# YOCO-style trunk: retention, memory attention and dilated attention over shared keys and values

A Trainium2 kernel in Tile, and a series of changes to it. Each change is traced through the code, then its result is given.

The kernel runs two residual blocks over 256 tokens of width 2048, with fp32 operands split into a high and a low part so that two or three matmuls stand for one product. `dense_cols` and `dense` stream weights through `wraw` and `wspl`, accumulate in PSUM and evict through the Scalar and Vector engines. Attention and normalisation are generators in `pending`, advanced by `step()` between matmuls, while six `strassen` generators in `woven` build the shared values during the key projections. SBUF tiles come from shared tags such as `big` with 30 slots, and PSUM holds `acc0`, `acc1`, `acc2` and two `att` banks. Tracked tile dependencies and slot releases order the engines.

## The inputs

The reference program's inputs, by name, type and shape:

~~~text
x: float32 [1, 256, 2048]
mem: float32 [1, 256, 2048]
norm_a: float32 [1, 2048]
w_in_a: float32 [1, 2048, 8192]
w_out_a: float32 [1, 3072, 2048]
norm_b: float32 [1, 2048]
w_in_b: float32 [1, 2048, 10240]
w_out_b: float32 [1, 3072, 2048]
w_mem_kv: float32 [2, 2048, 2048]
mem_norm_g: float32 [2048]
kv_norm_g: float32 [2048]
w_kv: float32 [2048, 12288]
final_norm_g: float32 [2048]
~~~

## The kernel

This version passes the check below.

~~~python
from collections import deque
from contextlib import ExitStack
import concourse.bass as bass
import concourse.tile as tile
from concourse import mybir
from concourse._compat import with_exitstack
from concourse.masks import make_identity
F32 = mybir.dt.float32
F32R = mybir.dt.float32r
AF = mybir.ActivationFunctionType
ALU = mybir.AluOpType
AX = mybir.AxisListType
P = 128
D = 2048
S = 256
KT = D // P
EPS = 1e-6
ISQ = float(128.0) ** -0.5
AHEAD = 100
RAW = 6
BIG = 30
SPL = 5
@with_exitstack
def yoco_trunk_kernel(
    ctx: ExitStack,
    tc: tile.TileContext,
    x, xt, memt,
    w_ac, w_ar, w_oa, w_b, w_ob, w_mk, w_mv, w_kc, w_vs,
    g_a, g_b, g_mem, g_kv, g_f,
    rope, decay, mask, out,
):
    nc = tc.nc
    pe, act, dve, pool, sp = nc.tensor, nc.scalar, nc.vector, nc.gpsimd, nc.sync
    const = ctx.enter_context(tc.tile_pool(name="const", bufs=1))
    big = ctx.enter_context(tc.tile_pool(name="big", bufs=BIG))
    wraw = ctx.enter_context(tc.tile_pool(name="wraw", bufs=RAW))
    wspl = ctx.enter_context(tc.tile_pool(name="wspl", bufs=SPL))
    tmp = ctx.enter_context(tc.tile_pool(name="tmp", bufs=2))
    small = ctx.enter_context(tc.tile_pool(name="small", bufs=4))
    psum = ctx.enter_context(tc.tile_pool(name="psum", bufs=1, space=bass.MemoryType.PSUM))
    dram = ctx.enter_context(tc.tile_pool(name="dram", bufs=1, space=bass.MemoryType.DRAM))
    turns = {"acc": 0, "att": 0, "spill": 0}
    woven = deque()
    def big_tile(dt=F32):
        return big.tile([P, 4, 256], dt, name="big")
    def big_pair():
        return big_tile(F32R), big_tile(F32R)
    def cols_pair():
        return [big.tile([P, 2, 2, S], F32R, name="big") for _ in range(2)]
    def xh(part, a):
        return part[a // 2][:, a % 2, 0, :]
    def xl(part, a):
        return part[a // 2][:, a % 2, 1, :]
    def xhl(part, a):
        return part[a // 2][:, a % 2].rearrange("p h s -> p (h s)")
    def flat(t):
        return t.rearrange("p a b -> p (a b)")
    def rows(t):
        return flat(t).rearrange("p (t c) -> p t c", t=2)
    def half(t, i):
        return flat(t)[:, i * 512:(i + 1) * 512]
    def two(ps):
        return ps.rearrange("p (a b) -> p a b", a=2)
    def twice(b):
        return b.unsqueeze(1).to_broadcast([P, 2, S])
    def acc_tile(name=None):
        if name is None:
            name = ("acc0", "acc1")[0 if woven else turns["acc"] % 2]
            turns["acc"] += 1
        return psum.tile([P, 2, 2, S], F32, name=name)
    def bank():
        turns["att"] += 1
        if not woven and turns["att"] % 3 == 0:
            return acc_tile("acc2")[:, 0].rearrange("p h s -> p (h s)")
        return psum.tile([P, 512], F32, name="att", bufs=2)
    def split(hi, lo, src):
        act.copy(hi, src)
        dve.tensor_tensor(lo, src, hi.bitcast(F32), ALU.subtract)
    def mm3(o, ah, al, bh, bl, first, last):
        pe.matmul(o, lhsT=ah, rhs=bh, start=first, stop=False, skip_group_check=True)
        pe.matmul(o, lhsT=ah, rhs=bl, start=False, stop=False, skip_group_check=True)
        pe.matmul(o, lhsT=al, rhs=bh, start=False, stop=last, skip_group_check=True)
    pending = deque()
    def step():
        while pending:
            try:
                next(pending[0])
                return
            except StopIteration:
                pending.popleft()
    def drain():
        while pending:
            step()
    def weave(n=1):
        for _ in range(n):
            while woven:
                try:
                    next(woven[0])
                    break
                except StopIteration:
                    woven.popleft()
    gain = const.tile([P, 4, KT], F32, name="gain")
    GA, GB, GM, GK = range(4)
    act.dma_start(out=gain[:, GM, :], in_=g_mem)
    warm = small.tile([P, 2], F32, name="warm", bufs=1)
    dve.memset(warm, 0.0)
    act.activation(warm, warm, AF.Tanh)
    ones = const.tile([P, P], F32, name="ones")
    dve.memset(ones, 1.0)
    warm_ps = bank()
    for _ in range(10):
        pe.matmul(warm_ps[:, 0:P], lhsT=ones, rhs=ones, start=True, stop=True)
    ident = const.tile([P, P], F32, name="ident")
    make_identity(nc, ident)
    mhalf = const.tile([P, 2], F32, name="mhalf")
    dve.memset(mhalf, -0.5)
    for i, g in ((GA, g_a), (GB, g_b), (GK, g_kv)):
        pool.dma_start(out=gain[:, i, :], in_=g)
    rope_t = const.tile([P, 2, S], F32, name="rope_t")
    pool.dma_start(out=rope_t, in_=rope)
    mask_t = const.tile([P, 2, 512], F32, name="mask_t")
    pool.dma_start(out=mask_t, in_=mask)
    class Norm:
        def __init__(self, name):
            self.name = name
            self.n = 0
        def add(self, src):
            for i in range(src.shape[-1] // 512):
                sq = tmp.tile([P, 512], F32, name="sm")
                act.activation(sq, src[:, i * 512:(i + 1) * 512], AF.Square)
                for a in range(2):
                    sv = sq[:, a * S:(a + 1) * S]
                    if self.n == 0:
                        self.sq = const.tile([P, S], F32, name="sqsum")
                        dve.tensor_copy(self.sq, sv)
                    else:
                        dve.tensor_tensor(self.sq, self.sq, sv, ALU.add)
                    self.n += 1
                yield
        def finish(self):
            for _ in range(4):
                yield
            ps = bank()
            for t in range(2):
                pe.matmul(ps[:, t:t + 1], lhsT=self.sq[:, t * P:(t + 1) * P], rhs=ones[:, 0:1],
                          start=(t == 0), stop=(t == 1), skip_group_check=True)
            self.rstd(ps[:, 0:2])
            for _ in range(3):
                yield
            self.spread()
        def rstd(self, ss):
            self.r = const.tile([P, 2], F32, name=f"r_{self.name}")
            dve.tensor_scalar(self.r, ss, 1.0 / D, EPS, ALU.mult, ALU.add)
            pool.tensor_tensor(self.r, self.r, mhalf, ALU.pow)
        def spread(self):
            ps = bank()
            for t in range(2):
                dg = tmp.tile([P, 512], F32, name="p")[:, 0:P]
                dve.tensor_scalar(dg, ident, self.r[:, t:t + 1], None, ALU.mult)
                pe.matmul(ps[:, t * P:(t + 1) * P], lhsT=ones, rhs=dg, start=(t == 0), stop=(t == 1), skip_group_check=True)
            self.b = const.tile([P, S], F32, name="nb", bufs=2)
            act.copy(self.b, ps[:, 0:S])
        def factors(self):
            nm = self.name
            self.bh = const.tile([P, S], F32, name="nbh")
            dve.tensor_scalar(self.bh, self.b, 0.5, None, ALU.mult)
            for f, v in (("hr", 0.5), ("sc", 1.0 / 16.0), ("nsc", -1.0 / 16.0), ("nsd", -ISQ)):
                o = const.tile([P, 2], F32, name=f"{f}_{nm}")
                dve.tensor_scalar(o, self.r, v, None, ALU.mult)
                setattr(self, f, o)
    class SplitCols:
        def __init__(self, src, g):
            self.src, self.g, self.raw, self.parts = src, g, {}, {}
        def load(self, i):
            if i not in self.raw:
                self.raw[i] = big_tile()
                sp.dma_start(out=self.raw[i], in_=self.src[:, i])
            return self.raw[i]
        def halves(self, i):
            if i not in self.parts:
                rv = self.load(i)
                self.parts[i] = part = cols_pair()
                for a in range(4):
                    gs = gain[:, self.g, 4 * i + a:4 * i + a + 1]
                    act.activation(xh(part, a), rv[:, a, :], AF.Copy, scale=gs)
                    dve.scalar_tensor_tensor(xl(part, a), rv[:, a, :], gs, xh(part, a).bitcast(F32), ALU.mult, ALU.subtract)
                    yield
        def __getitem__(self, i):
            for _ in self.halves(i):
                pass
            return self.parts[i]
    class SplitMix:
        def __init__(self):
            self.m, self.parts = {}, {}
        def tile(self, j):
            self.m[j] = big_tile()
            return self.m[j]
        def halves(self, j):
            if j not in self.parts:
                self.parts[j] = part = cols_pair()
                for i in range(2):
                    split(part[i][:, :, 0, :], part[i][:, :, 1, :], self.m[j][:, 2 * i:2 * i + 2, :])
                    yield
        def __getitem__(self, j):
            for _ in self.halves(j):
                pass
            return self.parts[j]
    def split_weights(raw, g, k0, n, wh, wl):
        with tc.high_priority(AHEAD):
            if g is None:
                split(wh, wl, raw)
                return
            w = 1024 // n
            for i in range(n):
                cs = slice(i * w, (i + 1) * w)
                gs = gain[:, g, k0 + i:k0 + i + 1]
                act.activation(wh[:, cs], raw[:, cs], AF.Copy, scale=gs)
                dve.scalar_tensor_tensor(wl[:, cs], raw[:, cs], gs, wh[:, cs].bitcast(F32), ALU.mult, ALU.subtract)
    def weights(src, g, k0, n, keep=False):
        raw = wraw.tile([P, 1024], F32, name="raw")
        sp.dma_start(out=raw, in_=src)
        if keep:
            wh, wl = flat(big_tile(F32R)), flat(big_tile(F32R))
        else:
            wh = wspl.tile([P, 1024], F32R, name="wh")
            wl = wspl.tile([P, 1024], F32R, name="wl")
        split_weights(raw, g, k0, n, wh, wl)
        w = 1024 // n
        return [(wh[:, i * w:(i + 1) * w], wl[:, i * w:(i + 1) * w]) for i in range(n)]
    def dense_cols_first(xs, xsrc, w, evict):
        ps = [acc_tile(), acc_tile()]
        for j in range(4):
            xs.raw[j] = big_tile()
            raw = [wraw.tile([P, 1024], F32, name="raw") for _ in range(2)]
            for a in range(4):
                cs = slice(a * S, (a + 1) * S)
                us = slice((a % 2) * 512, (a % 2) * 512 + 512)
                sp.dma_start(out=xs.raw[j][:, a, :], in_=xsrc[:, j, a, :])
                sp.dma_start(out=raw[a // 2][:, us].rearrange("p (i c) -> p i c", i=2), in_=w[0, :, j, :, cs].rearrange("i p c -> p i c"))
            halves = xs.halves(j)
            for u in range(2):
                wt = wspl.tile([P, 1024], F32R, name="wh")
                lt = wspl.tile([P, 1024], F32R, name="wl")
                for b in range(2):
                    a = 2 * u + b
                    us = slice(b * 512, (b + 1) * 512)
                    next(halves, None)
                    split(wt[:, us], lt[:, us], raw[u][:, us])
                    wh, wl = wt[:, us], lt[:, us]
                    part = xs.parts[j]
                    first, last = j == 0 and a == 0, j == 3 and a == 3
                    for ct in range(4):
                        c2 = slice(ct * P, (ct + 1) * P)
                        o = ps[ct // 2][:, ct % 2]
                        pe.matmul(o.rearrange("p h s -> p (h s)"), lhsT=wh[:, c2], rhs=xhl(part, a),
                                  start=first, stop=False, skip_group_check=True)
                        pe.matmul(o[:, 0, :], lhsT=wl[:, c2], rhs=xh(part, a), start=False, stop=last, skip_group_check=True)
            for _ in halves:
                pass
        for i in range(2):
            evict(i, ps[i])
    def dense_cols(xs, w, c, evict, g=None):
        for i in range(2):
            ps = acc_tile()
            for j in range(4):
                part = xs[j]
                for a, (wh, wl) in enumerate(weights(w[c, i, j], g, 4 * j, 4)):
                    first, last = j == 0 and a == 0, j == 3 and a == 3
                    for ct in range(2):
                        cs = slice(ct * P, (ct + 1) * P)
                        pe.matmul(ps[:, ct].rearrange("p h s -> p (h s)"), lhsT=wh[:, cs], rhs=xhl(part, a),
                                  start=first, stop=False, skip_group_check=True)
                        pe.matmul(ps[:, ct, 0, :], lhsT=wl[:, cs], rhs=xh(part, a),
                                  start=False, stop=last, skip_group_check=True)
                    if a % 2:
                        step()
                weave((2, 2, 1, 0)[j])
            if woven:
                with tc.high_priority(2 * AHEAD):
                    evict(i, ps)
                weave(3)
            else:
                evict(i, ps)
    def combine(raw, out):
        for jj in range(2):
            x11, x21 = raw[jj][:, :, 0:P], raw[jj][:, :, P:S]
            x12, x22 = raw[jj + 2][:, :, 0:P], raw[jj + 2][:, :, P:S]
            last = {}
            for name, u, v in ((5, x21, x22), (7, x21, x11), (6, x11, 5), (3, x12, 6)):
                d = tmp.tile([P, 4, P], F32, name=("sm", "p")[name % 2 if name != 5 else 0])
                dve.tensor_tensor(d, u, last.get(v) if isinstance(v, int) else v, ALU.subtract)
                last[name] = d
                t = big.tile([P, 2, 4, P], F32R, name="big")
                split(t[:, 0], t[:, 1], d)
                out[name, jj] = t
                yield
    def strassen(parts, comb, w, done, banks=[]):
        if not banks:
            t1, t2 = acc_tile("acc1"), acc_tile("acc2")
            banks.extend(t[:, i].rearrange("p h s -> p (h s)") for t in (t1, t2) for i in range(2))
        def own(kh, t):
            return lambda kt: (xh(parts[2 * kh + kt // 4], kt % 4)[:, t * P:(t + 1) * P], xl(parts[2 * kh + kt // 4], kt % 4)[:, t * P:(t + 1) * P])
        def com(n):
            return lambda kt: (comb[n, kt // 4][:, 0, kt % 4, :], comb[n, kt // 4][:, 1, kt % 4, :])
        def load(q, d):
            t = wraw.tile([P, 1024], F32, name="raw")
            sp.dma_start(out=t, in_=w[q, d])
            return t
        def ahead(f, *args):
            with tc.high_priority(AHEAD):
                f(*args)
        def product(ps, src, x, d, start, stop):
            wh = wspl.tile([P, 1024], F32R, name="wh")
            wl = wspl.tile([P, 1024], F32R, name="wl")
            ahead(split, wh, wl, src)
            for i in range(2):
                h, l = x(2 * d + i)
                cs = slice(i * 512, (i + 1) * 512)
                first, last = start and i == 0, stop and i == 1
                pe.matmul(ps, lhsT=h, rhs=wh[:, cs], start=first, stop=False, skip_group_check=True)
                pe.matmul(ps, lhsT=h, rhs=wl[:, cs], start=False, stop=False, skip_group_check=True)
                pe.matmul(ps, lhsT=l, rhs=wh[:, cs], start=False, stop=last, skip_group_check=True)
        b0, b1, b2, b3 = banks
        banks[:3] = [b2, b0, b1]
        keep = []
        o1, o2 = rows(big_tile()), rows(big_tile())
        for d in range(4):
            w11, w12, w22 = (load(q, d) for q in range(3))
            s1, s2 = flat(big_tile()), flat(big_tile())
            ahead(dve.tensor_tensor, s1, w11, w12, ALU.add)
            ahead(dve.tensor_tensor, w12, w12, w22, ALU.add)
            ahead(dve.tensor_tensor, s2, s1, w22, ALU.add)
            keep.append(s2)
            f, l = d == 0, d == 3
            product(b0, w12, com(7), d, f, l)
            if l:
                with tc.high_priority(2 * AHEAD):
                    c7 = tmp.tile([P, 512], F32, name="p12")
                    act.copy(c7, b0)
            yield
            product(b1, s1, com(5), d, f, l)
            if l:
                with tc.high_priority(2 * AHEAD):
                    c5 = tmp.tile([P, 512], F32, name="p")
                    act.copy(c5, b1)
            yield
            product(b2, w22, com(3), d, f, l)
            yield
            product(b3, w11, own(0, 0), d, f, l)
            if l:
                with tc.high_priority(2 * AHEAD):
                    dve.tensor_tensor(c5, c5, b3, ALU.subtract)
                    dve.tensor_tensor(o1[:, 1, :], b3, c7, ALU.subtract)
                    dve.tensor_tensor(o2[:, 0, :], b2, c5, ALU.add)
                    dve.tensor_tensor(o2[:, 1, :], c7, c5, ALU.add)
            yield
        for d in range(4):
            w21, s2 = load(3, d), keep[d]
            f, l = d == 0, d == 3
            product(b0, s2, com(6), d, f, l)
            if l:
                with tc.high_priority(2 * AHEAD):
                    for o, op in ((o2[:, 0, :], ALU.add), (o2[:, 1, :], ALU.add), (o1[:, 1, :], ALU.subtract)):
                        dve.tensor_tensor(o, o, b0, op)
            yield
            ahead(dve.tensor_tensor, s2, s2, w21, ALU.add)
            product(b1, s2, own(1, 1), d, f, l)
            if l:
                with tc.high_priority(2 * AHEAD):
                    dve.tensor_tensor(o1[:, 1, :], o1[:, 1, :], b1, ALU.add)
            yield
            product(b3, w21, own(1, 0), d, False, l)
            if l:
                with tc.high_priority(2 * AHEAD):
                    act.copy(o1[:, 0, :], b3)
                    done(o1, o2)
            yield
    def dense(xs, w, c, g=None, order=(0, 1, 2, 3), both=None, after=None):
        pt = acc_tile().rearrange("p t h s -> p t (h s)")
        ps = [pt[:, t, :] for t in range(2)]
        n = 4 * len(order)
        k = 0
        late = []
        def row_part(t, part, a, wh, wl, first, last):
            ts = slice(t * P, (t + 1) * P)
            pe.matmul(ps[t], lhsT=xh(part, a)[:, ts], rhs=wh, start=first, stop=False)
            pe.matmul(ps[t], lhsT=xh(part, a)[:, ts], rhs=wl, start=False, stop=False)
            pe.matmul(ps[t], lhsT=xl(part, a)[:, ts], rhs=wh, start=False, stop=last)
        for j in order:
            if len(order) > 4 and j == order[-1]:
                drain()
            part = xs[j]
            for u in range(2):
                keep = both is not None and k >= both
                for a, (wh, wl) in enumerate(weights(w[c, j, u], g, 4 * j + 2 * u, 2, keep), 2 * u):
                    first, last = k == 0, k == n - 1
                    k += 1
                    row_part(0, part, a, wh, wl, first, last)
                    if keep:
                        late.append((1, part, a, wh, wl, first, last))
                    else:
                        row_part(1, part, a, wh, wl, first, last)
                    step()
                    if len(order) > 4 and k % 2 == 0:
                        step()
        if after is not None:
            after(ps[0])
        for args in late:
            row_part(*args)
        return ps
    def fold(out, ps, f=1.0):
        if f == 1.0:
            act.copy(two(out), ps[:, :, 1, :])
            dve.tensor_tensor(two(out), ps[:, :, 0, :], two(out), ALU.add)
        else:
            act.activation(two(out), ps[:, :, 1, :], AF.Copy, scale=f)
            dve.scalar_tensor_tensor(two(out), ps[:, :, 0, :], f, two(out), ALU.mult, ALU.add)
    def cols_plain(*job):
        o = big_tile()
        dense_cols(*job[:3], lambda i, ps: fold(half(o, i), ps), *job[3:])
        return o
    def cols_plain2(*job):
        h, l = big_pair()
        def evict(i, ps):
            s_ = tmp.tile([P, 512], F32, name="sm")
            fold(s_, ps)
            split(half(h, i), half(l, i), s_)
        dense_cols(*job[:3], evict, *job[3:])
        return h, l
    def cols_scaled(b, *job):
        o = big_tile()
        def evict(i, ps):
            fold(half(o, i), ps)
            if b is not None:
                scale_half(o, i, b)
        dense_cols(*job[:3], evict, *job[3:])
        return o
    def scale_half(o, i, b):
        dve.tensor_tensor(two(half(o, i)), two(half(o, i)), twice(b), ALU.mult)
    def split_big(o):
        h, l = big_pair()
        split(flat(h), flat(l), flat(o))
        return h, l
    def rows_scaled(ps, r):
        o = rows(big_tile())
        for t in range(2):
            act.activation(o[:, t, :], ps[t], AF.Copy, scale=r[:, t:t + 1])
        return o
    def rows_scaled2(ps, r):
        h, l = big_pair()
        h, l = rows(h), rows(l)
        for t in range(2):
            act.activation(h[:, t, :], ps[t], AF.Copy, scale=r[:, t:t + 1])
            dve.scalar_tensor_tensor(l[:, t, :], ps[t], r[:, t:t + 1], h[:, t, :].bitcast(F32), ALU.mult, ALU.subtract)
        return h, l
    def gate_rows(ps, hr):
        o = rows(big_tile())
        for t in range(2):
            act.activation(o[:, t, :], ps[t], AF.Tanh, scale=hr[:, t:t + 1])
            dve.scalar_tensor_tensor(o[:, t, :], o[:, t, :], 1.0, ps[t], ALU.add, ALU.mult)
        return o
    def gate_cols(bh, *job):
        o = big_tile()
        def evict(i, ps):
            hv = half(o, i)
            fold(hv, ps, 0.5 if bh is None else 1.0)
            if bh is not None:
                dve.tensor_tensor(two(hv), two(hv), twice(bh), ALU.mult)
            th = tmp.tile([P, 512], F32, name="sm")
            act.activation(th, hv, AF.Tanh)
            dve.scalar_tensor_tensor(hv, th, 1.0, hv, ALU.add, ALU.mult)
        dense_cols(*job[:3], evict, *job[3:])
        return o
    def rotary(cosr, sinr, *job):
        h, l = big_pair()
        def evict(i, ps):
            z = tmp.tile([P, 512], F32, name="p12")
            fold(z, ps)
            s_ = two(z)
            a = tmp.tile([P, 2, S], F32, name="p")
            b = tmp.tile([P, 2, S], F32, name="sm")
            dve.tensor_tensor(a, s_, twice(cosr), ALU.mult)
            dve.tensor_tensor(b[0:64], s_[64:128], twice(sinr)[64:128], ALU.mult)
            dve.tensor_tensor(b[64:128], s_[0:64], twice(sinr)[0:64], ALU.mult)
            dve.tensor_tensor(flat(a), flat(a), flat(b), ALU.add)
            split(half(h, i), half(l, i), flat(a))
        dense_cols(*job[:3], evict, *job[3:])
        return h, l
    def mem_attention(q, k, v, gt, nrm, m):
        ph, pl = big_pair()
        ps_p = {}
        def scores(t):
            ts = slice(t * P, (t + 1) * P)
            ps = bank()
            for hd in range(2):
                for dt in range(2):
                    i = 2 * hd + dt
                    mm3(ps[:, hd * S:(hd + 1) * S], q[0][:, i, ts], q[1][:, i, ts], k[0][:, i, :], k[1][:, i, :], i == 0, i == 3)
            mx = small.tile([P, 2], F32, name="mx")
            dve.reduce_max(mx, two(ps), AX.X)
            nm = small.tile([P, 2], F32, name="nm")
            dve.tensor_scalar(nm, mx, nrm.nsc[:, t:t + 1], None, ALU.mult)
            p = tmp.tile([P, 512], F32, name="p")
            ls = small.tile([P, 2], F32, name="ls")
            for hd in range(2):
                act.activation(p[:, hd * S:(hd + 1) * S], ps[:, hd * S:(hd + 1) * S], AF.Exp,
                               bias=nm[:, hd:hd + 1], scale=nrm.sc[:, t:t + 1], accum_out=ls[:, hd:hd + 1])
            rl = small.tile([P, 2], F32, name="rl")
            dve.reciprocal(rl, ls)
            for hd in range(2):
                hs = slice(hd * S, (hd + 1) * S)
                dve.tensor_scalar(p[:, hs], p[:, hs], rl[:, hd:hd + 1], None, ALU.mult)
            ps_p[t] = p
        def turn(t):
            pt = bank()
            for i in range(4):
                pe.transpose(pt[:, i * P:(i + 1) * P], ps_p[t][:, i * P:(i + 1) * P], ident)
            pv = pt.rearrange("p (a b) -> p a b", a=4)
            ts = slice(t * P, (t + 1) * P)
            split(ph[:, :, ts], pl[:, :, ts], pv)
        def mixed(hd):
            po = bank()
            for dt in range(2):
                cs = slice(hd * S + dt * P, hd * S + (dt + 1) * P)
                for mt in range(2):
                    mm3(po[:, dt * S:(dt + 1) * S], v[0][:, mt, cs], v[1][:, mt, cs], ph[:, 2 * hd + mt, :], pl[:, 2 * hd + mt, :],
                        dt == 0 and mt == 0, dt == 1 and mt == 1)
            dve.tensor_tensor(half(m, hd), po, half(gt, hd), ALU.mult)
        scores(0)
        yield
        scores(1)
        yield
        yield
        turn(0)
        yield
        turn(1)
        yield
        yield
        mixed(0)
        yield
        mixed(1)
        yield
    def retention(h0, u, q, k, v, gt, hr, m):
        sd, mx = {}, {}
        def scores(i):
            dc = tmp.tile([P, 512], F32, name="sm")
            sp.dma_start(out=dc, in_=decay[h0 + i])
            ps = bank()
            for kt in range(2):
                ks = slice(kt * P, (kt + 1) * P)
                mm3(ps[:, kt * S:(kt + 1) * S], k[0][:, u + i, ks], k[1][:, u + i, ks], q[0][:, u + i, :], q[1][:, u + i, :], kt == 0, kt == 1)
            s = tmp.tile([P, 512], F32, name="p")
            dve.tensor_tensor(s, ps, dc, ALU.mult)
            sh = tmp.tile([P, 2, S], F32R, name="ph")
            sl = tmp.tile([P, 2, S], F32R, name="pl")
            split(flat(sh), flat(sl), s)
            sd[i] = (sh, sl)
        def values(i):
            sh, sl = sd[i]
            es = slice(i * S, (i + 1) * S)
            po = bank()
            for t in range(2):
                ts = slice(t * P, (t + 1) * P)
                for kt in range(2):
                    mm3(po[:, t * S:(t + 1) * S], sh[:, kt, ts], sl[:, kt, ts], v[0][:, kt, es], v[1][:, kt, es],
                        t == 0 and kt == 0, t == 1 and kt == 1)
            sq = small.tile([P, 2], F32, name="sq")
            junk = tmp.tile([P, 512], F32, name="sm")
            for t in range(2):
                act.activation(junk[:, t * S:(t + 1) * S], po[:, t * S:(t + 1) * S], AF.Square, accum_out=sq[:, t:t + 1])
            cf = small.tile([P, 2], F32, name="cf")
            dve.tensor_scalar(cf, sq, 1.0 / 256.0, EPS, ALU.mult, ALU.add)
            pool.tensor_tensor(cf, cf, mhalf[:, 0:2], ALU.pow)
            dve.tensor_tensor(cf, cf, hr, ALU.mult)
            mx[i] = tmp.tile([P, 512], F32, name="p12")
            for t in range(2):
                dve.scalar_tensor_tensor(mx[i][:, t * S:(t + 1) * S], po[:, t * S:(t + 1) * S], cf[:, t:t + 1], gt[:, t, es],
                                         ALU.mult, ALU.mult)
        def turn(i):
            ps = bank()
            for dt in range(2):
                for t in range(2):
                    pe.transpose(ps[:, dt * S + t * P:dt * S + (t + 1) * P], mx[i][:, t * S + dt * P:t * S + (dt + 1) * P], ident)
            act.copy(half(m, i), ps)
        scores(0)
        yield
        scores(1)
        yield
        yield
        values(0)
        yield
        values(1)
        yield
        yield
        turn(0)
        yield
        turn(1)
        yield
    def dilated(q, k, v, gt, nsd, m):
        ps_p, pt_ = {}, {}
        def scores(hd, t):
            ts = slice(t * P, (t + 1) * P)
            ps = bank()
            mm3(ps[:, 0:S], q[0][0][:, hd, ts], q[0][1][:, hd, ts], k[0][0][:, hd, :], k[0][1][:, hd, :], True, False)
            for i in (1, 2):
                pe.matmul(ps[:, P + i * P:2 * P + i * P], lhsT=q[i][:, hd, ts], rhs=k[i][:, hd, ts],
                          start=False, stop=(i == 2), skip_group_check=True)
            sm = tmp.tile([P, 512], F32, name="sm")
            mn = small.tile([P, 1], F32, name="mn")
            dve.tensor_tensor_reduce(out=sm, in0=ps, in1=mask_t[:, t, :], scale=nsd[:, t:t + 1], scalar=3.0e38,
                                     op0=ALU.add, op1=ALU.min, accum_out=mn)
            p = tmp.tile([P, 512], F32, name="p")
            ls = small.tile([P, 1], F32, name="ls1")
            act.activation(p, sm, AF.Exp, bias=mn, scale=-1.0, accum_out=ls)
            rl = small.tile([P, 1], F32, name="rl1")
            dve.reciprocal(rl, ls)
            dve.tensor_scalar(p, p, rl, None, ALU.mult)
            ps_p[hd, t] = p
        def turn(hd, t):
            ts = slice(t * P, (t + 1) * P)
            if t == 0:
                pt_[hd] = (tmp.tile([P, 2, S], F32R, name="ph"), tmp.tile([P, 2, S], F32R, name="pl"),
                           tmp.tile([P, 2, S], F32, name="p12"))
            ph, pl, p12 = pt_[hd]
            pt = bank()
            for i in range(4):
                pe.transpose(pt[:, i * P:(i + 1) * P], ps_p[hd, t][:, i * P:(i + 1) * P], ident)
            pv = pt.rearrange("p (a b) -> p a b", a=4)
            split(ph[:, :, ts], pl[:, :, ts], pv[:, 0:2, :])
            act.copy(p12[:, :, ts], pv[:, 2:4, :])
        def mixed(hd):
            hs = slice(hd * P, (hd + 1) * P)
            ph, pl, p12 = pt_[hd]
            po = bank()[:, 0:S]
            for kt in range(2):
                mm3(po, v[0][0][:, kt, hs], v[0][1][:, kt, hs], ph[:, kt, :], pl[:, kt, :], kt == 0, False)
            for i in (1, 2):
                for t in range(2):
                    ts = slice(t * P, (t + 1) * P)
                    pe.matmul(po[:, ts], lhsT=v[i][:, t, hs], rhs=p12[:, i - 1, ts], start=False, stop=(i == 2 and t == 1),
                              skip_group_check=True)
            dve.tensor_tensor(m[:, hd, :], po, gt[:, hd, :], ALU.mult)
        units = [(hd, t) for hd in range(4) for t in range(2)]
        for n in range(len(units) + 4):
            if n < len(units):
                scores(*units[n])
                yield
            if 0 <= n - 1 < len(units):
                hd, t = units[n - 1]
                turn(hd, t)
                yield
            if n >= 3 and n % 2 == 1 and (n - 3) // 2 < 4:
                mixed((n - 3) // 2)
                yield
    def turn_cols(xr, yt):
        for i in range(2):
            ps = bank()
            for ct in range(2):
                for t in range(2):
                    cs = slice((2 * i + ct) * P, (2 * i + ct + 1) * P)
                    pe.transpose(ps[:, ct * S + t * P:ct * S + (t + 1) * P], xr[:, t, cs], ident)
            act.copy(half(yt, i), ps)
            yield
    class Scaled:
        def __init__(self, g):
            self.g, self.src, self.raw, self.parts, self.gens = g, {}, {}, {}, {}
        def start(self, j):
            self.gens[j] = self.make(j)
            return self.gens[j]
        def make(self, j):
            self.raw[j] = big_tile()
            self.parts[j] = part = cols_pair()
            for i in range(2):
                for a in (2 * i, 2 * i + 1):
                    gs = gain[:, self.g, 4 * j + a:4 * j + a + 1]
                    dve.tensor_scalar(self.raw[j][:, a, :], self.src[j][:, a, :], gs, None, ALU.mult)
                split(part[i][:, :, 0, :], part[i][:, :, 1, :], self.raw[j][:, 2 * i:2 * i + 2, :])
                yield
        def __getitem__(self, j):
            for _ in self.gens[j]:
                pass
            return self.parts[j]
    def spill(t):
        d = dram.tile([P, 1024], F32, name=f"spill{turns['spill']}")
        turns["spill"] += 1
        pool.dma_start(out=d, in_=t)
        return d
    def fetch(d):
        t = big_tile()
        pool.dma_start(out=flat(t), in_=d)
        return t
    n_m, n_x = Norm("m"), Norm("x")
    ms = SplitCols(memt, GM)
    xs = SplitCols(xt, GA)
    def stats_m():
        for i in range(4):
            yield from n_m.add(flat(ms.raw[i]))
        yield from n_m.finish()
        yield
        for i in range(2):
            scale_half(mk0, i, n_m.b)
            yield
        mk_a.append(split_big(mk0))
        yield
    def stats_x():
        for i in range(4):
            yield from n_x.add(flat(xs.raw[i]))
        yield from n_x.finish()
        yield
        n_x.factors()
        dve.tensor_tensor(cosr, cosr, n_x.b, ALU.mult)
        dve.tensor_tensor(sinr, sinr, n_x.b, ALU.mult)
        yield
        for i in range(4):
            yield from xs.halves(i)
    mk_a = []
    cosr, sinr = rope_t[:, 0, :], rope_t[:, 1, :]
    mk0 = big_tile()
    dense_cols_first(ms, memt, w_mk[0, 0:1], lambda i, ps: fold(half(mk0, i), ps))
    pending.append(stats_m())
    mk1 = cols_scaled(None, ms, w_mk[0], 1)
    drain()
    for i in range(2):
        scale_half(mk1, i, n_m.b)
    mk_a.append(split_big(mk1))
    def load_x():
        for i in range(4):
            xs.load(i)
            for _ in range(4):
                yield
    pending.append(load_x())
    pending.append(stats_x())
    mv_a = [rows_scaled2(dense(ms, w_mv[0], c), n_m.r) for c in range(2)]
    drain()
    mix = SplitMix()
    for c in range(2):
        mq = cols_plain2(xs, w_ac, 4 + c)
        gm = gate_cols(n_x.bh, xs, w_ac, 6 + c)
        pending.append(mem_attention(mq, mk_a[c], mv_a[c], gm, n_x, mix.tile(4 + c)))
        pending.append(mix.halves(4 + c))
    for hg in range(2):
        qT = rotary(cosr, sinr, xs, w_ac, hg)
        kT = rotary(cosr, sinr, xs, w_ac, 2 + hg)
        for u in range(2):
            m = 2 * hg + u
            v = rows_scaled2(dense(xs, w_ar, m), n_x.r)
            gt = gate_rows(dense(xs, w_ar, 4 + m), n_x.hr)
            pending.append(retention(2 * m, 2 * u, qT, kT, v, gt, n_x.hr, mix.tile(m)))
            pending.append(mix.halves(m))
    x1, x1d = [], []
    yk, yb = Scaled(GK), Scaled(GB)
    ms2 = SplitCols(memt, GM)
    part = const.tile([P, 2, 4], F32, name="part")
    ORDER = (4, 5, 0, 1, 2, 3)
    for c in range(4):
        xr = rows(big_tile())
        sp.dma_start(out=xr, in_=x[:, :, c * 512:(c + 1) * 512])
        if c > 1:
            pending.append(ms2.halves(2 * c - 4))
            pending.append(ms2.halves(2 * c - 3))
        ps = dense(mix, w_oa, c, order=ORDER)
        for t in range(2):
            dve.tensor_tensor(xr[:, t, :], xr[:, t, :], ps[t], ALU.add)
            junk = tmp.tile([P, 512], F32, name="sm")
            act.activation(junk, xr[:, t, :], AF.Square, accum_out=part[:, t, c:c + 1])
        x1d.append(spill(xr.rearrange("p t c -> p (t c)")))
        x1.append(xr)
    n_y = Norm("y")
    for f, v in (("sc", 1.0 / 16.0), ("nsc", -1.0 / 16.0), ("nsd", -ISQ)):
        o = const.tile([P, 2], F32, name=f"{f}_y")
        dve.memset(o, v)
        setattr(n_y, f, o)
    comb = {}
    def make_y():
        ss = small.tile([P, 2], F32, name="ss")
        dve.tensor_reduce(ss, part, AX.X, ALU.add)
        n_y.rstd(ss)
        yield
        for c in range(4):
            for t in range(2):
                act.activation(x1[c][:, t, :], x1[c][:, t, :], AF.Copy, scale=n_y.r[:, t:t + 1])
            yield
            yk.src[c] = yb.src[c] = big_tile()
            yield from turn_cols(x1[c], yk.src[c])
            yield from yk.start(c)
    pending.append(make_y())
    mk_b = [spill(flat(cols_scaled(n_m.b, ms2, w_mk[1], c))) for c in range(2)]
    mv_b = [spill(rows_scaled(dense(ms2, w_mv[1], c), n_m.r).rearrange("p t c -> p (t c)")) for c in range(2)]
    drain()
    kd, vd = {}, {}
    def done(p):
        def f(o1, o2):
            for n, o in ((2 * p, o1), (2 * p + 1, o2)):
                vd[n // 4, n % 4] = spill(o.rearrange("p t c -> p (t c)"))
        return f
    pending.append(combine(yk.raw, comb))
    for i in range(3):
        for hg in range(4):
            kd[i, hg] = spill(flat(cols_plain(yk, w_kc, 4 * i + hg)))
            if not kd.keys() - {(0, 0)}:
                drain()
                for p in range(6):
                    woven.append(strassen(yk, comb, w_vs[p], done(p)))
    while woven:
        weave()
    mkb2, mvb2 = {}, {}
    def split_big_rows(o):
        h, l = big_pair()
        split(flat(h), flat(l), flat(o))
        return rows(h), rows(l)
    def split_kv(c):
        mkb2[c] = split_big(fetch(mk_b[c]))
        yield
        mvb2[c] = split_big_rows(fetch(mv_b[c]))
        yield
    for j in range(4):
        pending.append(yb.start(j))
    mix = SplitMix()
    for c in range(2):
        pending.append(split_kv(c))
        mq = cols_plain2(yb, w_b, 16 + c)
        drain()
        gm = gate_cols(None, yb, w_b, 18 + c)
        pending.append(mem_attention(mq, mkb2[c], mvb2[c], gm, n_y, mix.tile(4 + c)))
    for hg in range(4):
        q, k, v = [], [], []
        for i in range(3):
            q.append((cols_plain2 if i == 0 else cols_plain)(yb, w_b, 4 * i + hg))
            kk = fetch(kd[i, hg])
            k.append(split_big(kk) if i == 0 else kk)
            vv = fetch(vd[i, hg])
            v.append(split_big_rows(vv) if i == 0 else rows(vv))
        if hg == 3:
            pending.append(mix.halves(4))
            pending.append(mix.halves(5))
        gt = gate_cols(None, yb, w_b, 12 + hg)
        pending.append(dilated(q, k, v, gt, n_y.nsd, mix.tile(hg)))
    x1 = [rows(fetch(d)) for d in x1d]
    part2 = const.tile([P, 2, 4], F32, name="part")
    def finish_chunk(c, t, ps):
        y = x1[c][:, t, :]
        dve.tensor_tensor(y, y, ps, ALU.add)
        junk = tmp.tile([P, 512], F32, name="sm")
        act.activation(junk, y, AF.Square, accum_out=part2[:, t, c:c + 1])
    def gain_chunk(c, t, gf):
        y = x1[c][:, t, :]
        dve.tensor_tensor(y, y, gf, ALU.mult)
    def finish_rows(t, gf):
        ss = small.tile([P, 1], F32, name="ss1")
        dve.tensor_reduce(ss, part2[:, t, :], AX.X, ALU.add)
        r = small.tile([P, 1], F32, name="rf")
        dve.tensor_scalar(r, ss, 1.0 / D, EPS, ALU.mult, ALU.add)
        pool.tensor_tensor(r, r, mhalf[:, 0:1], ALU.pow)
        gain_chunk(3, t, gf)
        for c in range(4):
            y = x1[c][:, t, :]
            if c % 2:
                act.activation(y, y, AF.Copy, scale=r)
            else:
                dve.tensor_scalar(y, y, r, None, ALU.mult)
            sp.dma_start(out=out[:, t, c * 512:(c + 1) * 512], in_=y)
    for c in range(4):
        gf = tmp.tile([P, 512], F32, name="p12")
        sp.dma_start(out=gf, in_=g_f[0:1, c * 512:(c + 1) * 512].broadcast_to([P, 512]))
        if c < 3:
            ps = dense(mix, w_ob, c, order=ORDER)
            for t in range(2):
                finish_chunk(c, t, ps[t])
                gain_chunk(c, t, gf)
        else:
            def first_half(ps0):
                finish_chunk(3, 0, ps0)
                finish_rows(0, gf)
            ps = dense(mix, w_ob, c, order=ORDER, both=12, after=first_half)
            finish_chunk(3, 1, ps[1])
            finish_rows(1, gf)
def _perm(np):
    t = np.arange(S)
    p = (t % 4) * 64 + ((t // 4) % 4) * 16 + t // 16
    order = np.empty(S, np.int64)
    order[p] = t
    return order
def _tables(np):
    f = np.float32
    t = _perm(np)
    inv = (f(1.0) / (f(10000.0) ** np.linspace(0.0, 1.0, 64, dtype=f))).astype(f)
    ang = t.astype(f)[:, None] * inv[None, :]
    c, s = np.cos(ang).T.astype(f), np.sin(ang).T.astype(f)
    rope = np.empty((P, 2, S), f)
    rope[:64, 0], rope[64:, 0] = c, c
    rope[:64, 1], rope[64:, 1] = s, -s
    rel = t[None, :] - t[:, None]
    lg = np.log1p(-(f(2.0) ** (f(-5.0) - np.arange(8, dtype=f)))).astype(np.float64)
    dec = np.where(rel >= 0, np.exp(np.maximum(rel, 0)[None] * lg[:, None, None]), 0.0) * 128.0 ** -0.5
    decay = dec.astype(f).reshape(8, 2, P, S).transpose(0, 2, 1, 3)
    d = t[:, None] - t[None, :]
    ok = [(d >= 0) & (d <= 128)] + [(d >= 0) & (d % n == 0) for n in (4, 16)]
    mask = np.empty((P, 2, 512), f)
    for tt in range(2):
        r = slice(tt * P, (tt + 1) * P)
        mask[:, tt, 0:256] = np.where(ok[0][r], 0.0, -1e30)
        for i in (1, 2):
            mask[:, tt, P + i * P:2 * P + i * P] = np.where(ok[i][r, r], 0.0, -1e30)
    return rope, np.ascontiguousarray(decay), mask
_ORDER = ["x", "xt", "memt", "w_ac", "w_ar", "w_oa", "w_b", "w_ob", "w_mk", "w_mv", "w_kc", "w_vs",
          "g_a", "g_b", "g_mem", "g_kv", "g_f", "rope", "decay", "mask"]
def kernel(x, mem, norm_a, w_in_a, w_out_a, norm_b, w_in_b, w_out_b, w_mem_kv, mem_norm_g, kv_norm_g, w_kv, final_norm_g):
    import numpy as np
    import concourse.bacc as bacc
    from concourse.bass_utils import run_bass_kernel_spmd
    order = _perm(np)
    def cat(w, *spans):
        w = np.asarray(w)
        return np.concatenate([w[:, a:b] for a, b in spans], axis=1)
    def rblocks(w):
        w = np.asarray(w)
        k, c = w.shape
        return w.reshape(k // 512, 2, 2, P, c // 512, 512).transpose(4, 0, 1, 3, 2, 5).reshape(c // 512, k // 512, 2, P, 1024)
    def sblocks(w):
        w = np.asarray(w)
        k, c = w.shape
        w = w.reshape(2, k // 512, 2, P, c // 1024, 2, 512).transpose(4, 0, 5, 1, 3, 2, 6)
        return np.stack([w[:, 0, 0], w[:, 0, 1], w[:, 1, 1], w[:, 1, 0]], axis=1).reshape(c // 1024, 4, k // 512, P, 1024)
    def cblocks(w):
        w = np.asarray(w)
        k, c = w.shape
        return w.reshape(k // 512, 4, P, c // 512, 2, S).transpose(3, 4, 0, 2, 1, 5).reshape(c // 512, 2, k // 512, P, 1024)
    def token_rows(a):
        return a.reshape(2, P, D).transpose(1, 0, 2)
    def token_cols(a):
        return a.T.reshape(4, 4, P, S).transpose(2, 0, 1, 3)
    def col_gain(g):
        return np.asarray(g).reshape(KT, P).T
    xp, mp = np.asarray(x)[0][order], np.asarray(mem)[0]
    rope, decay, mask = _tables(np)
    data = {
        "x": token_rows(xp), "xt": token_cols(xp), "memt": token_cols(mp),
        "w_ac": cblocks(cat(w_in_a[0], (0, 2048), (6144, 8192))), "w_ar": rblocks(cat(w_in_a[0], (2048, 6144))),
        "w_oa": rblocks(w_out_a[0]), "w_b": cblocks(w_in_b[0]), "w_ob": rblocks(w_out_b[0]),
        "w_mk": np.stack([cblocks(cat(w_mem_kv[i], (0, 1024))) for i in range(2)]),
        "w_mv": np.stack([rblocks(cat(w_mem_kv[i], (1024, 2048))) for i in range(2)]),
        "w_kc": cblocks(cat(w_kv, (0, 2048), (4096, 6144), (8192, 10240))),
        "w_vs": sblocks(cat(w_kv, (2048, 4096), (6144, 8192), (10240, 12288))),
        "g_a": col_gain(norm_a[0]), "g_b": col_gain(norm_b[0]), "g_mem": col_gain(mem_norm_g), "g_kv": col_gain(kv_norm_g),
        "g_f": np.asarray(final_norm_g).reshape(1, D), "rope": rope, "decay": decay, "mask": mask,
    }
    nc = bacc.Bacc("TRN2", target_bir_lowering=False, num_devices=1, dynamic_dma_scratch_size=4096)
    arrays, args = {}, []
    for name in _ORDER:
        a = np.ascontiguousarray(data[name])
        arrays[f"in_{name}_dram"] = a
        args.append(nc.dram_tensor(f"in_{name}_dram", a.shape, mybir.dt.from_np(a.dtype), kind="ExternalInput").ap())
    args.append(nc.dram_tensor("out_0_dram", (P, 2, D), F32, kind="ExternalOutput").ap())
    with tile.TileContext(nc) as tc:
        yoco_trunk_kernel(tc, *args)
    r = run_bass_kernel_spmd(nc, [arrays], core_ids=[0])
    got = r.results[0]["out_0_dram"].transpose(1, 0, 2).reshape(S, D)
    res = np.empty_like(got)
    res[order] = got
    return res[None]
~~~

## The check

Each version is built for the chip and then run in the instruction-level simulator with its race detector on. The run must end, and the outputs must be finite and agree with the reference within bounds. A version can fail by a data race (a PSUM bank conflict among them), a semaphore race, a deadlock, NaN or inf, wrong values, a read of memory that it has not written, or a refusal by the build. The simulator fills memory that was never written with NaN and refuses most reads of bytes that still belong to an earlier tile. Tile gives a tile its slot at its first write; tiles of one tag take their slots in the order in which the code first writes them, while other ready work may be reordered; a deadlock over slots is found when the kernel is built.

## Change 1, to the kernel above

~~~diff
--- before.py
+++ after.py
@@ -259,26 +259,30 @@
                 pass
         for i in range(2):
             evict(i, ps[i])
-    def dense_cols(xs, w, c, evict, g=None):
+    def dense_cols(xs, w, c, evict, g=None, name=None):
         for i in range(2):
-            ps = acc_tile()
+            if woven and i:
+                ps = [psum.tile([P, 512], F32, name="att", bufs=2).rearrange("p (c h s) -> p c h s", c=1, h=2) for _ in range(2)]
+                at = [p[:, 0] for p in ps]
+            else:
+                ps = acc_tile(name if i == 0 else None)
+                at = [ps[:, ct] for ct in range(2)]
             for j in range(4):
                 part = xs[j]
                 for a, (wh, wl) in enumerate(weights(w[c, i, j], g, 4 * j, 4)):
                     first, last = j == 0 and a == 0, j == 3 and a == 3
                     for ct in range(2):
                         cs = slice(ct * P, (ct + 1) * P)
-                        pe.matmul(ps[:, ct].rearrange("p h s -> p (h s)"), lhsT=wh[:, cs], rhs=xhl(part, a),
+                        pe.matmul(at[ct].rearrange("p h s -> p (h s)"), lhsT=wh[:, cs], rhs=xhl(part, a),
                                   start=first, stop=False, skip_group_check=True)
-                        pe.matmul(ps[:, ct, 0, :], lhsT=wl[:, cs], rhs=xh(part, a),
+                        pe.matmul(at[ct][:, 0, :], lhsT=wl[:, cs], rhs=xh(part, a),
                                   start=False, stop=last, skip_group_check=True)
                     if a % 2:
                         step()
-                weave((2, 2, 1, 0)[j])
+                weave(2)
             if woven:
-                with tc.high_priority(2 * AHEAD):
+                with tc.high_priority(AHEAD // 2):
                     evict(i, ps)
-                weave(3)
             else:
                 evict(i, ps)
     def combine(raw, out):
@@ -326,11 +330,9 @@
         o1, o2 = rows(big_tile()), rows(big_tile())
         for d in range(4):
             w11, w12, w22 = (load(q, d) for q in range(3))
-            s1, s2 = flat(big_tile()), flat(big_tile())
+            s1 = flat(big_tile())
             ahead(dve.tensor_tensor, s1, w11, w12, ALU.add)
             ahead(dve.tensor_tensor, w12, w12, w22, ALU.add)
-            ahead(dve.tensor_tensor, s2, s1, w22, ALU.add)
-            keep.append(s2)
             f, l = d == 0, d == 3
             product(b0, w12, com(7), d, f, l)
             if l:
@@ -344,6 +346,9 @@
                     c5 = tmp.tile([P, 512], F32, name="p")
                     act.copy(c5, b1)
             yield
+            s2 = flat(big_tile())
+            ahead(dve.tensor_tensor, s2, s1, w22, ALU.add)
+            keep.append(s2)
             product(b2, w22, com(3), d, f, l)
             yield
             product(b3, w11, own(0, 0), d, f, l)
@@ -409,12 +414,15 @@
             row_part(*args)
         return ps
     def fold(out, ps, f=1.0):
-        if f == 1.0:
-            act.copy(two(out), ps[:, :, 1, :])
-            dve.tensor_tensor(two(out), ps[:, :, 0, :], two(out), ALU.add)
-        else:
-            act.activation(two(out), ps[:, :, 1, :], AF.Copy, scale=f)
-            dve.scalar_tensor_tensor(two(out), ps[:, :, 0, :], f, two(out), ALU.mult, ALU.add)
+        o = two(out)
+        parts = [(o[:, c:c + 1], p) for c, p in enumerate(ps)] if isinstance(ps, list) else [(o, ps)]
+        for v, p in parts:
+            if f == 1.0:
+                act.copy(v, p[:, :, 1, :])
+                dve.tensor_tensor(v, p[:, :, 0, :], v, ALU.add)
+            else:
+                act.activation(v, p[:, :, 1, :], AF.Copy, scale=f)
+                dve.scalar_tensor_tensor(v, p[:, :, 0, :], f, v, ALU.mult, ALU.add)
     def cols_plain(*job):
         o = big_tile()
         dense_cols(*job[:3], lambda i, ps: fold(half(o, i), ps), *job[3:])
@@ -427,13 +435,13 @@
             split(half(h, i), half(l, i), s_)
         dense_cols(*job[:3], evict, *job[3:])
         return h, l
-    def cols_scaled(b, *job):
+    def cols_scaled(b, *job, name=None):
         o = big_tile()
         def evict(i, ps):
             fold(half(o, i), ps)
             if b is not None:
                 scale_half(o, i, b)
-        dense_cols(*job[:3], evict, *job[3:])
+        dense_cols(*job[:3], evict, *job[3:], name=name)
         return o
     def scale_half(o, i, b):
         dve.tensor_tensor(two(half(o, i)), two(half(o, i)), twice(b), ALU.mult)
@@ -718,7 +726,7 @@
     mk0 = big_tile()
     dense_cols_first(ms, memt, w_mk[0, 0:1], lambda i, ps: fold(half(mk0, i), ps))
     pending.append(stats_m())
-    mk1 = cols_scaled(None, ms, w_mk[0], 1)
+    mk1 = cols_scaled(None, ms, w_mk[0], 1, name="acc2")
     drain()
     for i in range(2):
         scale_half(mk1, i, n_m.b)
@@ -726,8 +734,7 @@
     def load_x():
         for i in range(4):
             xs.load(i)
-            for _ in range(4):
-                yield
+            yield
     pending.append(load_x())
     pending.append(stats_x())
     mv_a = [rows_scaled2(dense(ms, w_mv[0], c), n_m.r) for c in range(2)]
@@ -785,7 +792,11 @@
             yield from yk.start(c)
     pending.append(make_y())
     mk_b = [spill(flat(cols_scaled(n_m.b, ms2, w_mk[1], c))) for c in range(2)]
-    mv_b = [spill(rows_scaled(dense(ms2, w_mv[1], c), n_m.r).rearrange("p t c -> p (t c)")) for c in range(2)]
+    mv_b = []
+    for c in range(2):
+        if c:
+            pending.append(combine(yk.raw, comb))
+        mv_b.append(spill(rows_scaled(dense(ms2, w_mv[1], c), n_m.r).rearrange("p t c -> p (t c)")))
     drain()
     kd, vd = {}, {}
     def done(p):
~~~

This change puts the second half of each woven dense_cols into two att banks, evens out the weave, moves s2 later in strassen, starts mk1 in acc2, shortens load_x and queues a combine during mv_b. Two things are to be checked: whether fold reads every list of att banks with matching shapes, even when woven empties mid-half, and whether strassen reads complete comb tiles after both combine calls.

`dense_cols` binds `ps` once per half, to a list of two `att` tiles viewed as [P, 1, 2, 256] or to one accumulator of [P, 2, 2, 256]. `fold` tests `isinstance(ps, list)` and never looks at `woven`. For a list it pairs `o[:, c:c + 1]`, [P, 1, 256], with `p[:, :, 1, :]` of the same shape, for c = 0 and 1.

Six generators of 28 yields make 168, and a woven call weaves 16 times. Ten calls spend 160, and the first half of the eleventh spends the last eight. Its second half still finds the exhausted generator in `woven` and takes `att`; `weave(2)` at j = 0 pops it. The plain `evict(i, ps)` receives the list, and the shapes agree.

`make_y` has 21 yields and the two `mk_b` calls give 32 steps, so four `yk.raw` tiles exist before the first combine is queued. Each combine writes eight tiles in eight yields. The second replaces every entry of `comb` and is drained before `woven.append`. `com(n)` looks `comb` up when called, so `strassen` reads that complete set.

Verdict: it passes the check.

Result: the version passed the check.

## Change 2, on top of change 1

~~~diff
--- before.py
+++ after.py
@@ -726,7 +726,7 @@
     mk0 = big_tile()
     dense_cols_first(ms, memt, w_mk[0, 0:1], lambda i, ps: fold(half(mk0, i), ps))
     pending.append(stats_m())
-    mk1 = cols_scaled(None, ms, w_mk[0], 1, name="acc2")
+    mk1 = cols_scaled(None, ms, w_mk[0], 1)
     drain()
     for i in range(2):
         scale_half(mk1, i, n_m.b)
@@ -734,7 +734,8 @@
     def load_x():
         for i in range(4):
             xs.load(i)
-            yield
+            for _ in range(4):
+                yield
     pending.append(load_x())
     pending.append(stats_x())
     mv_a = [rows_scaled2(dense(ms, w_mv[0], c), n_m.r) for c in range(2)]
@@ -804,12 +805,10 @@
             for n, o in ((2 * p, o1), (2 * p + 1, o2)):
                 vd[n // 4, n % 4] = spill(o.rearrange("p t c -> p (t c)"))
         return f
-    pending.append(combine(yk.raw, comb))
     for i in range(3):
         for hg in range(4):
             kd[i, hg] = spill(flat(cols_plain(yk, w_kc, 4 * i + hg)))
             if not kd.keys() - {(0, 0)}:
-                drain()
                 for p in range(6):
                     woven.append(strassen(yk, comb, w_vs[p], done(p)))
     while woven:
~~~

This change returns mk1 to the default accumulators, restores the four yields per load in load_x, and removes the second combine with its drain, leaving the combine queued during mv_b. Two things are to be checked: whether all eight comb tiles are written from finished yk.raw tiles before strassen reads them, and whether the big slots suffice while comb stays live from mv_b through the woven products.

`make_y` yields once after `n_y.rstd(ss)` and five times for each of four c, 21 in all. The two `mk_b` calls make 16 steps each, so `make_y` is finished and popped before `mv_b` begins. At c = 1 the combine is alone in `pending`; its eight yields cover `jj` 0 and 1, four tiles each, and `dense` steps 16 times. The `drain()` after `mv_b` follows. `strassen` is appended only after the first `cols_plain`, so all eight entries of `comb` come from finished `yk.raw` tiles.

During that `dense` call 8 `yk.parts`, 4 `yk.raw`, 4 shared `src` and 8 `ms2` parts hold 24 of 30 slots. Comb tiles beyond the free slots can take those of `ms2` parts, whose last readers are this call's matmuls, and those read no comb tile.

Later `yk.raw` is gone: 8 comb, 8 parts and 4 `src` make 20. Four `s2`, one `s1`, `o1`, `o2` and one `cols_plain` output bring it to 28, within 30.

Verdict: it passes the check.

Result: the version passed the check.

## Change 3, on top of change 1

~~~diff
--- before.py
+++ after.py
@@ -279,10 +279,11 @@
                                   start=False, stop=last, skip_group_check=True)
                     if a % 2:
                         step()
-                weave(2)
+                weave((2, 2, 1, 0)[j])
             if woven:
-                with tc.high_priority(AHEAD // 2):
+                with tc.high_priority(2 * AHEAD):
                     evict(i, ps)
+                weave(3)
             else:
                 evict(i, ps)
     def combine(raw, out):
@@ -330,9 +331,11 @@
         o1, o2 = rows(big_tile()), rows(big_tile())
         for d in range(4):
             w11, w12, w22 = (load(q, d) for q in range(3))
-            s1 = flat(big_tile())
+            s1, s2 = flat(big_tile()), flat(big_tile())
             ahead(dve.tensor_tensor, s1, w11, w12, ALU.add)
             ahead(dve.tensor_tensor, w12, w12, w22, ALU.add)
+            ahead(dve.tensor_tensor, s2, s1, w22, ALU.add)
+            keep.append(s2)
             f, l = d == 0, d == 3
             product(b0, w12, com(7), d, f, l)
             if l:
@@ -804,12 +807,10 @@
             for n, o in ((2 * p, o1), (2 * p + 1, o2)):
                 vd[n // 4, n % 4] = spill(o.rearrange("p t c -> p (t c)"))
         return f
-    pending.append(combine(yk.raw, comb))
     for i in range(3):
         for hg in range(4):
             kd[i, hg] = spill(flat(cols_plain(yk, w_kc, 4 * i + hg)))
             if not kd.keys() - {(0, 0)}:
-                drain()
                 for p in range(6):
                     woven.append(strassen(yk, comb, w_vs[p], done(p)))
     while woven:
~~~

This change restores the earlier weave counts and eviction priority, computes s2 beside s1 at the top of the strassen loop, and removes the second combine with its drain. Two things are to be checked: whether keep[d] in the second strassen loop is the s2 of block d, and whether comb is complete from the combine queued during mv_b when strassen first reads it.

The version it starts from already computes `s2` once per d, after the second `yield` of the first loop: `s2 = flat(big_tile())`, the add, then `keep.append(s2)`. The diff adds the same add and the same append at the top of the loop and leaves those three lines in place. Each d therefore appends twice, and four trips leave eight entries in `keep`: indices 0 and 1 belong to block 0, 2 and 3 to block 1, 4 to 7 to blocks 2 and 3.

The second loop reads `w21, s2 = load(3, d), keep[d]`. Block 1 gets block 0's sum, and blocks 2 and 3 get block 1's. `product(b0, s2, com(6), d, f, l)` and, after `w21` is added, `product(b1, s2, own(1, 1), d, f, l)` multiply, for d from 1 to 3, activations of block d by a sum built on another block's weights.

At the second place `comb` is whole: the combine's eight yields fit in the 16 steps of the second `mv_b` pass, and `drain()` follows.

All tiles read are written, all shapes match, and the four entries of `keep` that are never read give up their slots once written, so nothing stalls. `b0` and `b1` carry the wrong products into `o1` and `o2`, which `done` spills as the shared values, and the output is wrong.

Verdict: it gives wrong values.

Result: the version gave wrong values.

~~~text
output 0 (1, 256, 2048): relative error 1.037e+00 (under 2e-2 is asked for); farthest at (0, 97, 1616): 7.85845422744751 for -8.903542518615723
~~~

## Change 4, on top of change 1

~~~diff
--- before.py
+++ after.py
@@ -279,10 +279,11 @@
                                   start=False, stop=last, skip_group_check=True)
                     if a % 2:
                         step()
-                weave(2)
+                weave((2, 2, 1, 0)[j])
             if woven:
-                with tc.high_priority(AHEAD // 2):
+                with tc.high_priority(2 * AHEAD):
                     evict(i, ps)
+                weave(3)
             else:
                 evict(i, ps)
     def combine(raw, out):
@@ -330,9 +331,11 @@
         o1, o2 = rows(big_tile()), rows(big_tile())
         for d in range(4):
             w11, w12, w22 = (load(q, d) for q in range(3))
-            s1 = flat(big_tile())
+            s1, s2 = flat(big_tile()), flat(big_tile())
             ahead(dve.tensor_tensor, s1, w11, w12, ALU.add)
             ahead(dve.tensor_tensor, w12, w12, w22, ALU.add)
+            ahead(dve.tensor_tensor, s2, s1, w22, ALU.add)
+            keep.append(s2)
             f, l = d == 0, d == 3
             product(b0, w12, com(7), d, f, l)
             if l:
@@ -346,9 +349,6 @@
                     c5 = tmp.tile([P, 512], F32, name="p")
                     act.copy(c5, b1)
             yield
-            s2 = flat(big_tile())
-            ahead(dve.tensor_tensor, s2, s1, w22, ALU.add)
-            keep.append(s2)
             product(b2, w22, com(3), d, f, l)
             yield
             product(b3, w11, own(0, 0), d, f, l)
@@ -734,7 +734,8 @@
     def load_x():
         for i in range(4):
             xs.load(i)
-            yield
+            for _ in range(4):
+                yield
     pending.append(load_x())
     pending.append(stats_x())
     mv_a = [rows_scaled2(dense(ms, w_mv[0], c), n_m.r) for c in range(2)]
@@ -792,11 +793,7 @@
             yield from yk.start(c)
     pending.append(make_y())
     mk_b = [spill(flat(cols_scaled(n_m.b, ms2, w_mk[1], c))) for c in range(2)]
-    mv_b = []
-    for c in range(2):
-        if c:
-            pending.append(combine(yk.raw, comb))
-        mv_b.append(spill(rows_scaled(dense(ms2, w_mv[1], c), n_m.r).rearrange("p t c -> p (t c)")))
+    mv_b = [spill(rows_scaled(dense(ms2, w_mv[1], c), n_m.r).rearrange("p t c -> p (t c)")) for c in range(2)]
     drain()
     kd, vd = {}, {}
     def done(p):
~~~

This change restores the earlier weave counts, eviction priority, s2 placement, load_x pacing and mv_b line, keeping the att banks in woven dense_cols and acc2 for mk1. Two things are to be checked: whether the acc2 tile of mk1 can be released before a bank call in stats_m needs acc2, and whether evict handles the att list when woven empties during the half.

`dense_cols` steps eight times per half. Of the two halves of `mk1`, the first takes `acc2` and the second `acc0`. In `stats_m`, steps 1 to 8 are the `add` yields and 9 to 12 the first wait in `finish`. Step 13 makes the second `bank` call, after `warm_ps`, and gets `att`. Steps 14 and 15 wait; step 16 enters `spread`, whose `bank` call is the third and gets `acc2`. The first half of `mk1` was folded after step 8, and that `fold` needs only its own matmuls and the slot of `o`. The `acc2` tile is thus released without help from `stats_m`.

A woven half weaves 2 + 2 + 1 + 0 + 3 = 8 times, and six generators of 28 yields make 168. Ten calls and the first half of the eleventh use exactly these. The last half still sees a non-empty `woven`, takes two `att` tiles, and at j = 0 the exhausted generator is popped. The `else` branch calls `evict(i, ps)` with the list. `fold` selects by `isinstance(ps, list)` and pairs [P, 1, 256] with [P, 1, 256], so both banks are evicted.

Verdict: it passes the check.

Result: the version passed the check.

## Change 5, on top of change 1

~~~diff
--- before.py
+++ after.py
@@ -441,7 +441,7 @@
             fold(half(o, i), ps)
             if b is not None:
                 scale_half(o, i, b)
-        dense_cols(*job[:3], evict, *job[3:], name=name)
+        dense_cols(*job[:3], evict, *job[3:])
         return o
     def scale_half(o, i, b):
         dve.tensor_tensor(two(half(o, i)), two(half(o, i)), twice(b), ALU.mult)
@@ -804,12 +804,10 @@
             for n, o in ((2 * p, o1), (2 * p + 1, o2)):
                 vd[n // 4, n % 4] = spill(o.rearrange("p t c -> p (t c)"))
         return f
-    pending.append(combine(yk.raw, comb))
     for i in range(3):
         for hg in range(4):
             kd[i, hg] = spill(flat(cols_plain(yk, w_kc, 4 * i + hg)))
             if not kd.keys() - {(0, 0)}:
-                drain()
                 for p in range(6):
                     woven.append(strassen(yk, comb, w_vs[p], done(p)))
     while woven:
~~~

This change stops cols_scaled from passing name to dense_cols, so mk1 uses the default accumulators, and removes the second combine with its drain. Two things are to be checked: whether the drain after mv_b leaves every comb tile written before strassen reads it, and whether mk1 and the stats_m steps interleaved with it can each get their PSUM slots under the resulting acc0 and acc1 order.

`pending.append(combine(yk.raw, comb))` at c = 1 of `mv_b` is the only combine left. By then `make_y`, with 21 yields, has been consumed by the 32 steps of the two `mk_b` calls, so `yk.raw` holds four written tiles. The generator has eight yields, one after each tile, and the `dense` call around it steps 16 times. `drain()` then empties the queue, and only after the first `cols_plain` are the `strassen` generators appended. Nothing is queued in between, so the removed drain had only the removed combine to run. Each read of `comb` follows the `split` that wrote it as a tracked dependency.

`dense_cols_first` took `acc0` and `acc1`, leaving `turns["acc"]` at 2. With `name` dropped, the halves of `mk1` take `acc0` and then `acc1`, each free once its fold, emitted earlier in the code, has read it. The 16 steps inside `mk1` make two `bank` calls: the second since the start, which gets `att`, and the third, which gets `acc2`. The two streams share no PSUM tag, so neither waits on the other's slot.

Verdict: it passes the check.

Result: the version passed the check.

## Change 6, on top of change 1

~~~diff
--- before.py
+++ after.py
@@ -804,12 +804,10 @@
             for n, o in ((2 * p, o1), (2 * p + 1, o2)):
                 vd[n // 4, n % 4] = spill(o.rearrange("p t c -> p (t c)"))
         return f
-    pending.append(combine(yk.raw, comb))
     for i in range(3):
         for hg in range(4):
             kd[i, hg] = spill(flat(cols_plain(yk, w_kc, 4 * i + hg)))
             if not kd.keys() - {(0, 0)}:
-                drain()
                 for p in range(6):
                     woven.append(strassen(yk, comb, w_vs[p], done(p)))
     while woven:
~~~

This change removes the combine queued after mv_b and the drain before the strassen generators are appended, leaving only the combine queued during the second mv_b pass. Two things are to be checked: whether that combine runs after make_y has filled yk.raw and ends before strassen reads comb, and whether the big slots suffice with comb live beside the ms2 parts and later the strassen tiles.

`combine` is a generator, so its body runs when `step()` reaches it. `make_y` was queued before `mk_b`; its 21 yields fit in the 32 steps of the two `cols_scaled` calls, and the 16 steps of `mv_b` at c = 0 find the queue empty. `yk.raw` therefore has keys 0 to 3 when the combine is queued at c = 1. Its first eight steps write four tiles for each `jj`, the ninth pops it, and `drain()` stands behind. The first `strassen` body starts at a `weave` in the second `cols_plain`, when `comb` has eight entries, and tracked dependencies hold the matmuls behind the splits.

Beside the 8 `ms2` parts live 8 `yk.parts`, 4 `yk.raw` and 4 `src`: 24 of 30 `big` slots. Comb tiles that find no slot can take those of `ms2.parts[0]` and its successors, released by matmuls that need `wraw`, `wspl` and an accumulator but no comb tile.

After the combine `yk.raw` is free. Comb, parts and `src` hold 20; four `s2`, one `s1`, `o1`, `o2` and a `cols_plain` output add 8. The 28 fit.

Verdict: it passes the check.

Result: the version passed the check.

## Change 7, on top of change 4

~~~diff
--- before.py
+++ after.py
@@ -281,7 +281,7 @@
                         step()
                 weave((2, 2, 1, 0)[j])
             if woven:
-                with tc.high_priority(2 * AHEAD):
+                with tc.high_priority(AHEAD // 2):
                     evict(i, ps)
                 weave(3)
             else:
@@ -726,7 +726,7 @@
     mk0 = big_tile()
     dense_cols_first(ms, memt, w_mk[0, 0:1], lambda i, ps: fold(half(mk0, i), ps))
     pending.append(stats_m())
-    mk1 = cols_scaled(None, ms, w_mk[0], 1, name="acc2")
+    mk1 = cols_scaled(None, ms, w_mk[0], 1)
     drain()
     for i in range(2):
         scale_half(mk1, i, n_m.b)
~~~

This change lowers the priority of woven evictions in dense_cols from 2 * AHEAD to AHEAD // 2 and returns mk1 to the default accumulators. Two things are to be checked: whether the acc0 and att tiles of woven dense_cols are always released for the next half when evict yields to strassen work, and whether mk1's halves get acc0 and acc1 only after dense_cols_first has evicted them.

`tc.high_priority(AHEAD // 2)` changes only which ready instruction is taken first. The eviction of a woven half reads that half's matmuls and needs one `big` slot for `o`; it uses no tile of `strassen`. `strassen` accumulates in `acc1` and `acc2`, while `dense_cols` uses `acc0` for its first half and two `att` tiles, with `bufs=2`, for its second. The next tile of either tag waits only for an eviction that stands earlier in the code.

The `big` slot is available: 8 comb tiles, 8 `yk.parts`, 4 `src`, four `s2`, one `s1`, `o1`, `o2` and `o` make 28 of 30. A delayed eviction holds later matmuls back, but each of these waits points backwards in the code, so they form no circle.

`dense_cols_first` leaves `turns["acc"]` at 2, so `mk1` takes `acc0` and then `acc1`. Both were written first by `dense_cols_first`, whose loop `evict(i, ps[i])` precedes `mk1`. Each slot passes on when its fold has read it. The `bank` calls of `stats_m` during `mk1` get `att` and `acc2`, outside both tags.

Verdict: it passes the check.

Result: the version passed the check.
